# A change to a kernel

A Trainium2 kernel in raw Bass for eight cores. Each change is traced through the code before it is run; then its result is given, and at the end why.

## The inputs

From the reference program:

~~~python
D_MODEL = 1024
BATCH = 8
SEQ = 2048
DEPTH = 4
N_MIXERS = 3
N_A_LAYERS = (DEPTH + 2) // 3
N_B_LAYERS = (DEPTH + 1) // 3
N_C_LAYERS = DEPTH // 3
A_CHUNK = 128
A_GROUPS = 8
A_WIDTH = 3 * D_MODEL
A_GROUP_DIM = A_WIDTH // A_GROUPS
B_WIDTH = D_MODEL
B_WINDOWS = (2, 4, 8, 16)
B_GROUPS = len(B_WINDOWS)
B_GROUP_DIM = B_WIDTH // B_GROUPS
C_WIDTH = D_MODEL
C_KERNEL = 31
MLP_HIDDEN = 4 * D_MODEL
EPS = 1e-6
kernel_name = "interleaved_gmlp_pool_conformer_trunk"
def setup_inputs(seed: int = 0) -> dict:
    key = jax.random.key(seed)
    ks = iter(jax.random.split(key, 32))
    def nrm(shape, scale):
        return jax.random.normal(next(ks), shape, jnp.float32) * scale
    def gain(shape, noise=0.05):
        return 1.0 + nrm(shape, noise)
    na, nb, nc = N_A_LAYERS, N_B_LAYERS, N_C_LAYERS
    return {
        "x": nrm((BATCH, SEQ, D_MODEL), 1.0),
        "norm_mix": gain((DEPTH, D_MODEL)),
        "norm_mlp": gain((DEPTH, D_MODEL)),
        "norm_final": gain((D_MODEL,)),
        "a_w_in": nrm((na, D_MODEL, 2 * A_WIDTH), D_MODEL ** -0.5),
        "a_b_in": nrm((na, 2 * A_WIDTH), 0.01),
        "a_vn_g": gain((na, A_WIDTH)),
        "a_vn_b": nrm((na, A_WIDTH), 0.01),
        "a_w_s": nrm((na, A_GROUPS, A_CHUNK, A_CHUNK), A_CHUNK ** -0.5),
        "a_b_s": gain((na, A_GROUPS, A_CHUNK), 0.1),
        "a_w_out": nrm((na, A_WIDTH, D_MODEL), A_WIDTH ** -0.5),
        "b_w_in": nrm((nb, D_MODEL, B_WIDTH), D_MODEL ** -0.5),
        "b_w_grp": nrm((nb, B_GROUPS, B_GROUP_DIM, B_GROUP_DIM), B_GROUP_DIM ** -0.5),
        "b_b_grp": nrm((nb, B_GROUPS, B_GROUP_DIM), 0.01),
        "b_scale": gain((nb, B_WIDTH), 0.1),
        "b_w_out": nrm((nb, B_WIDTH, D_MODEL), B_WIDTH ** -0.5),
        "c_w_in": nrm((nc, D_MODEL, 2 * C_WIDTH), D_MODEL ** -0.5),
        "c_w_dw": nrm((nc, C_KERNEL, C_WIDTH), C_KERNEL ** -0.5),
        "c_b_dw": nrm((nc, C_WIDTH), 0.01),
        "c_ln_g": gain((nc, C_WIDTH)),
        "c_ln_b": nrm((nc, C_WIDTH), 0.01),
        "c_w_out": nrm((nc, C_WIDTH, D_MODEL), C_WIDTH ** -0.5),
        "m_w1": nrm((DEPTH, D_MODEL, MLP_HIDDEN), D_MODEL ** -0.5),
        "m_w2": nrm((DEPTH, MLP_HIDDEN, D_MODEL), MLP_HIDDEN ** -0.5),
    }
~~~

## The kernel

This version passes the check below. Parts that the changes do not touch are left out, as marked.

~~~python
import numpy as np
from contextlib import ExitStack
import concourse.bass as bass
import concourse.mybir as mybir
from concourse.bass_utils import run_bass_kernel_spmd
F32 = mybir.dt.float32
F32R = mybir.dt.float32r
BF16 = mybir.dt.bfloat16
AF = mybir.ActivationFunctionType
ALU = mybir.AluOpType
DSIZE = {F32: 4, F32R: 4, BF16: 2}
D = 1024
KC = 8
AW = 3072
ACJ = 24
HID = 4096
EPS = 1e-6
# ... lines 18 to 46 left out
def build_pvec(inp):
    pv = np.zeros((128, NPCOL), dtype=np.float32)
    def put(name, v):
        c = _cols(v)
        pv[:, PCOLS[name]:PCOLS[name] + c.shape[1]] = c
# ... lines 52 to 60 left out
    put("b_scale", inp["b_scale"][0])
    pv[:, PCOLS["c_mask"]:PCOLS["c_mask"] + 8] = np.arange(128)[:, None] % 8 == np.arange(8)[None, :]
# ... lines 63 to 68 stand in the diff
        self.lo, self.hi = lo, hi
        self.w = set()
        self.r = set()
        self.subs = []
        self.dead = False
        if lo is not None:
            keep = []
            for o in Res.live:
                if o.lo < hi and lo < o.hi:
                    self.r |= o.used()
                    o.kill()
                    if o.lo < lo:
                        keep.append(Res._rest(o, o.lo, lo))
                    if o.hi > hi:
                        keep.append(Res._rest(o, hi, o.hi))
                else:
                    keep.append(o)
            keep.append(self)
            Res.live = keep
    def used(self):
        u = self.w | self.r
        for x in self.subs:
            u |= x.used()
        return u
    def kill(self):
        self.dead = True
        for x in self.subs:
            x.kill()
    @staticmethod
    def _rest(o, lo, hi):
        n = Res()
        n.lo, n.hi, n.r, n.dead = lo, hi, o.used(), True
        return n
    def split(self, n):
        l = []
        for _ in range(n):
            x = Res()
            x.w, x.r = set(self.w), set(self.r)
            l.append(x)
        self.subs += l
        return l
class Lazy:
    def __init__(self, bank, f):
        self.bank, self.f = bank, f
    def get(self):
        return self.f(self.bank.phys)
class Bank(Res):
    def __init__(self):
        super().__init__()
        self.refs = []
        self.phys = None
    def v(self, f=lambda t: t[:]):
        return Lazy(self, f)
def _r(a):
    return a.get() if isinstance(a, Lazy) else a
def I(_method, *args, **kwargs):
# ... lines 125 to 130 stand in the diff
class Sched:
    ENGS = ("pe", "act", "dve", "pool", "sp")
# ... lines 133 to 143 left out
    def op(self, eng, fns, rd=(), wr=(), cost=0.1, dma=None, nbytes=0, table=None, after=(), tag="", port=False):
# ... lines 145 to 147 left out
        o.i, o.eng, o.fns, o.cost, o.dma, o.nbytes, o.table, o.tag = len(self.ops), eng, fns, cost, dma, nbytes, table, tag
        o.port = port or (eng == "pool" and dma is None)
# ... lines 150 to 186 left out
        order = {e: [] for e in self.ENGS}
# ... lines 188 to 277 left out
        self.order = order
        self.total = max(o.end for o in ops)
    def emit(self, block, banks):
# ... lines 281 to 331 left out
        def play(eng):
            def body(e):
# ... lines 334 to 337 left out
                for lst, o in plan[eng]:
# ... lines 339 to 345 left out
                    o.fns[-1](e).then_inc(sems[o.pos], 1 if o.dma is None else 16)
# ... lines 347 to 359 left out
def c_pe(n, cols=512):
    return n * (cols * 0.4167 + 1.5) * 1e-3 if cols >= 256 else n * 0.06
# ... lines 362 to 375 stand in the diff
    NT = S // 512
    nc = bass.Bass("TRN2", target_bir_lowering=False)
    es = ExitStack()
    Res.live = []
    sc = Sched(nc, es)
    kinds = sorted(set(l % 3 for l in layers))
    dram = {}
    def din(name, shape):
        dram[name] = nc.dram_tensor(name, list(shape), F32, kind="ExternalInput").ap()
# ... lines 385 to 396 left out
    if 2 in kinds:
# ... lines 398 to 400 left out
        din("c_b_dw", (D,))
        din("c_w_out", (1, 2, 128, 4096))
# ... lines 403 to 409 stand in the diff
    used = {}
    def place(name, shape, dt, off, nres):
        used[name] = used.get(name, 0) + 1
# ... lines 413 to 416 left out
    def pers(name, shape, dt, nres=1):
        t, rs, size = place(name, shape, dt, cur[0], nres)
        cur[0] += (size + 31) // 32 * 32
        return t, rs
    X_OFF = cur[0]
    xT, x_r = pers("xT", (128, KC, S), F32, KC * NT)
    x_part = {}
    def xr(kc, tt, cs=slice(0, 512)):
        return x_part[(kc, tt, cs.start)] if cs.stop - cs.start < 512 else x_r[kc * NT + tt]
# ... lines 426 to 430 left out
    pv, (pv_res,) = pers("pv", (128, NPCOL), F32)
    onesr, (onesr_res,) = pers("onesr", (128, 128), F32R)
# ... lines 433 to 440 stand in the diff
        sqb.append((t, nc.alloc_sbuf_tensor_at(f"sqr{i}", [128, 512], F32R, offset=r.lo), r))
    sacc, (sacc_r,) = pers("sacc", (128, 512), F32)
    acc1, (acc1_r,) = pers("acc", (128, 512), F32R)
    rsb = [pers(f"rs{i}", (128, 512), F32) for i in range(2)]
    Z0 = cur[0]
    def zone(name, shape, dt, off, nres=1):
        return place(name, shape, dt, Z0 + off, nres)[:2]
    def xzone(name, shape, dt, off, nres=1):
# ... lines 449 to 452 left out
    last_load = [None]
    w_ops = []
    def take_slot():
        i = ring_n[0] % NSLOT
        ring_n[0] += 1
        return ring[i]
    def load_w(name, idx, blk, view, after=(), parts=1):
        a, b = view
        t, r, key = take_slot()
        n = a * b // parts
        rs = r.split(parts) if parts > 1 else [r]
        for i in range(parts):
            last_load[0] = sc.op("pool", I("dma_start", out=t[:, i * n:(i + 1) * n], in_=dram[name][idx, blk, :, i * n:(i + 1) * n],
                                           max_dma_last_dim=8192), wr=[rs[i]], cost=0.95,
                                 dma=key if i == 0 else sc.dma_key(f"{name}_{idx}_{blk}_{i}"), nbytes=512 * n, after=after[i] if parts > 1 and after else after, tag="load")
            w_ops.append(last_load[0])
        return t[:, 0:a * b].rearrange("p (a b) -> p a b", a=a), rs if parts > 1 else r
    def sp_dma(name, out, in_, rd=(), wr=(), nbytes=0, after=()):
        return sc.op("sp", I("dma_start", out=out, in_=in_), rd=rd, wr=wr, cost=0.06, dma=sc.dma_key(name),
                     nbytes=nbytes, after=after, tag=name)
    sp_dma("params", pv[:], dram["pvec"], wr=[pv_res], nbytes=128 * NPCOL * 4)
    first_x = []
    def load_x(tt, qs=range(4), after=()):
# ... lines 476 to 481 left out
        for tt in range(1, NT):
            load_x(tt)
    sc.op("dve", I("memset", onesf[:], 1.0), wr=[onesf_res])
    sc.op("dve", I("tensor_scalar", out=onesr[:], in0=onesf[:], scalar1=1.0 / D, scalar2=None, op0=ALU.mult),
          rd=[onesf_res], wr=[onesr_res])
# ... lines 487 to 509 stand in the diff
              rd=rd + [eps_res], wr=wr, cost=c_act(n), table="lnexp", tag="ln")
        sc.op("act", I("activation", out=out, in_=out, func=AF.Exp, scale=-0.5), wr=wr, cost=c_act(n), table="lnexp", tag="exp")
# ... lines 512 to 514 left out
    def warm(n, after=()):
        bk = Bank()
        sc.op("pe", [MM(bk.v(lambda t: t[:, 0:128]), sel[:], sel[:], True, True) for _ in range(n)], rd=[sel_res], wr=[bk], cost=c_pe(n, 128),
              after=after, tag="warm")
    def rms(tt, dst=None, mode="pool", cs=slice(0, 512), after=()):
# ... lines 520 to 523 left out
        bk = Bank()
# ... lines 525 to 550 left out
    def scale_x(kc, tt, gcol, out, wr, eng):
        if eng == "act":
            return sc.op("act", I("activation", out=out, in_=xs(kc, tt), func=AF.Copy, scale=pv[:, gcol + kc:gcol + kc + 1]),
                  rd=[xr(kc, tt), pv_res], wr=wr, cost=c_act(), tag="xg")
# ... lines 555 to 659 stand in the diff
            self.gcol = PCOLS[f"norm_mix{l}"]
            self.bucol, self.vgcol, self.vbcol = PCOLS[f"a_bu{ia}"], PCOLS[f"a_vng{ia}"], PCOLS[f"a_vnb{ia}"]
            self.h = [None] * NT
# ... lines 663 to 671 stand in the diff
            wmb, (wmb_r,) = self.wmb = zone("a_wmb", (128, 8, 128), BF16, SM_OFF + 12 * KB)
            ws, (ws_r,) = zone("a_ws", (128, 8, 128), F32, off)
# ... lines 674 to 680 left out
            for half in range(2):
# ... lines 682 to 684 left out
                for cj in range(half * 12, half * 12 + 12):
                    g = cj // 3
                    j = g - half * 4
# ... lines 688 to 700 stand in the diff
                xv_r = [Res(X_OFF + vp * 4 * S + 4096 + c * 1024, X_OFF + vp * 4 * S + 5120 + c * 1024) for c in range(4) for vp in range(6)]
            def vr(tt, c, vp):
# ... lines 703 to 866 left out
            for tt in range(NT):
                if not first or tt not in (pair or (0,)):
                    for vp in range(6):
# ... lines 870 to 877 stand in the diff
                USP(tt)
# ... lines 879 to 881 left out
                elif pair and tt == 1:
                    load_x(2, (3,), after=last_sp)
# ... lines 884 to 889 stand in the diff
        def __init__(self, l):
            self.gcol = PCOLS[f"norm_mix{l}"]
            self.h = [None] * NT
            self.rs = {}
# ... lines 894 to 914 stand in the diff
                sc.op("act", I("activation", out=wgs[:, k, :], in_=wg[:, k, :], func=AF.Copy, scale=pv[:, bscol + k:bscol + k + 1]),
                      rd=[wg_r, pv_res], wr=[wgs_r[k]], cost=c_act(256), tag="wgs")
# ... lines 917 to 932 left out
            for hh in range(2):
                w_, wr_ = wo[hh]
                for j in range(4):
                    dc = hh * 4 + j
                    sc.op("pe", [MM(bk.v(lambda t, dc=dc: t[:, 2 * dc:2 * dc + 2]), w_[:, ec, j * 128:(j + 1) * 128], bp[:, ec, :],
# ... lines 938 to 961 stand in the diff
                hT, hr = h[tt]
                for hh in range(2):
                    w_, wr_ = load_w("b_w_in", 0, hh, (8, 512))
# ... lines 965 to 981 left out
            def P(tt):
                for g in range(4):
# ... lines 984 to 986 left out
                    for c in range(2):
                        ini, ri = (0.0, []) if tt == 0 else (carry[:, g, c:c + 1], [ca_r[g]])
                        sc.op("dve", I("tensor_tensor_scan", out=src[:, c, :], data0=t[:, c, 16:W], data1=t[:, c, 16 - wn:W - wn],
                                       initial=ini, op0=ALU.add, op1=ALU.subtract), rd=[tr] + ri, wr=[sr[c]], cost=1.15, port=True,
                              tag="scan")
# ... lines 992 to 998 stand in the diff
                    if tt == 0:
# ... lines 1000 to 1006 left out
            def S2(tt):
                for dc in range(KC):
                    bk = Bank()
                    hh = dc // 4
                    for half in ((0, 1, 2, 3),):
                        order = [(g, kk) for g in half for kk in range(2)]
                        sc.op("pe", [MM(bk.v(), wf[:, 2 * g + kk, dc * 128:(dc + 1) * 128], pl[(tt, g)][0][:, kk, :],
                                        g == 0 and kk == 0, g == 3 and kk == 1) for g, kk in order],
                              rd=[wf_r[2 * (2 * g + kk) + hh] for g, kk in order] + [pl[(tt, g)][1][kk] for g, kk in order],
                              wr=[bk], cost=c_pe(8), tag="S2")
# ... lines 1017 to 1022 stand in the diff
                    if h[tt + 1] is None:
                        self.norm(tt + 1)
# ... lines 1025 to 1030 stand in the diff
    class MixC:
        def __init__(self, l):
            self.gcol = PCOLS[f"norm_mix{l}"]
# ... lines 1034 to 1061 stand in the diff
            E += 128 + 1920
            mv, mv_r = zone("c_mv", (128, 16, 2), F32, E, 16)
# ... lines 1064 to 1090 left out
            def proj(Q, c0, nc_, s, w, wr_, yb, yr):
                bk = Bank()
# ... lines 1093 to 1107 stand in the diff
                    inv_sqrt(rr[:], crms_bk.v(lambda t: t[:, 0:32]), [crms_bk], [rr_r], 32)
                if Q == 0 and s < CRMS[-1]:
# ... lines 1110 to 1114 left out
            early = []
# ... lines 1116 to 1172 left out
            def ur(i, q):
                u_r = ub[i][1]
# ... lines 1175 to 1182 stand in the diff
            cms = {}
            built = {}
            def build(i, j):
                Q = stages[i][0]
                built[(i, j)] = taps(*units[i][j], *cms[Q], "dve" if j % 4 == 3 or i > 2 and j % 2 else "pool")
            for i, (Q, c0, nc_) in enumerate(stages):
                if c0 == 0:
                    w, wr_ = load_w("c_w_in", 0, Q, (8, 512))
# ... lines 1191 to 1230 left out
                bn(3, q)
# ... lines 1232 to 1238 stand in the diff
            for kc in range(3, KC):
                for tt in range(NT):
# ... lines 1241 to 1305 left out
            for qg in range(4):
# ... lines 1307 to 1311 left out
                for dc in range(0 if qg else 5, KC):
                    bk = Bank()
                    cwo(qg, dc, bk, 0, KC)
# ... lines 1315 to 1322 stand in the diff
    sc.dma_key("out")
    def store(tt, cs=slice(0, 512)):
        n = cs.stop - cs.start
        rs = None
        if final:
            rs = rms(tt, None, "pe" if n == 128 else "dve" if tt == NT - 2 else "pool", cs)
        parts = n < 512
# ... lines 1330 to 1334 left out
        def end():
            k = KC // 2 if n == 128 else 2
            for k0 in range(0, KC, k):
                rr = [xr(kc, tt, cs) for kc in range(k0, k0 + k)]
                x_ = xT[:, k0:k0 + k, tt * 512 + cs.start:tt * 512 + cs.stop]
                if final and parts:
                    sc.op("dve", I("tensor_tensor", out=x_, in0=x_, in1=rs[0].unsqueeze(1).broadcast_to([128, k, n]), op=ALU.mult),
                          rd=[rs[1]], wr=rr, cost=c_dve(k * n), port=True, tag="fin")
                elif final:
                    for kc in range(k0, k0 + k):
                        sc.op("dve", I("scalar_tensor_tensor", out=xs(kc, tt), in0=xs(kc, tt), scalar=pv[:, gain_f + kc:gain_f + kc + 1],
                                       in1=rs[0], op0=ALU.mult, op1=ALU.mult), rd=[rs[1], pv_res], wr=[xr(kc, tt)],
                              cost=c_dve(n), port=True, tag="fin")
                sc.op("sp", I("dma_start", out=out_d[tt, :, k0:k0 + k, cs], in_=x_), rd=rr, cost=0.06, dma="out", nbytes=128 * 4 * k * n,
                      tag="out")
        return end
    mixers = []
# ... lines 1352 to 1361 stand in the diff
    sc.schedule()
# ... lines 1363 to 1369 left out
def tiles(w, rows, cols):
    L, K, N = w.shape
    w = w.reshape(L, K // (128 * rows), rows, 128, N // cols, cols).transpose(0, 4, 1, 3, 2, 5)
    return w.reshape(L, -1, 128, rows * cols)
def in_maps_for(inp, x_shards, layers, final):
    f = lambda k: np.asarray(inp[k], dtype=np.float32)
    kinds = set(l % 3 for l in layers)
    shared = {"pvec": build_pvec(inp)}
# ... lines 1378 to 1387 left out
    if 2 in kinds:
# ... lines 1389 to 1392 left out
        for s in range(16):
            for j in range(3):
                for q in range(16):
                    lag = 16 * j + q - s
                    if 0 <= lag < CK:
                        taps[s, :, :, j, q] = wdw[CK - 1 - lag].reshape(128, 8).T
        shared["c_taps"] = taps.reshape(1, 128, 4, 32 * 48).transpose(0, 2, 1, 3)
# ... lines 1400 to 1407 stand in the diff
        m = dict(shared)
# ... lines 1409 to 1420 left out
~~~

## The check

Each version is built for the chip and then run in the instruction-level simulator with its race detector on. The run must end, and the outputs must be finite and agree with the reference within bounds. A version can fail by a data race, a semaphore race, a deadlock, NaN or inf, wrong values, a read of memory that it has not written, or a refusal by the build. The simulator fills memory that was never written with NaN and refuses most reads of bytes that still belong to an earlier tile.

## Change 1, to the kernel above

~~~diff
--- before.py
+++ after.py
@@ -63,6 +63,7 @@
     put("c_lng", inp["c_ln_g"][0])
     put("c_lnb", inp["c_ln_b"][0])
     return pv
+KORDER = (0, 4, 1, 5, 2, 6, 3, 7)
 class Res:
     live = []
     def __init__(self, lo=None, hi=None):
@@ -125,6 +126,8 @@
     return lambda e: getattr(e, _method)(*[_r(a) for a in args], **{k: _r(v) for k, v in kwargs.items()})
 def MM(out, lhsT, rhs, start, stop):
     return I("matmul", out, lhsT=lhsT, rhs=rhs, start=start, stop=stop)
+def MORE(out, lhsT, rhs, start, stop):
+    return I("matmul", out, lhsT=lhsT, rhs=rhs, start=start, stop=stop, skip_group_check=True)
 class Op:
     __slots__ = ("i", "eng", "fns", "deps", "cost", "dma", "nbytes", "banks", "table", "users", "left",
                  "ready", "start", "end", "pos", "val", "know", "tag", "port")
@@ -362,14 +365,14 @@
 def c_act(n=512):
     return 0.19 + n / 1250.0
 def c_dve(n=512, mode=1):
-    return 0.09 + n / (960.0 * mode)
+    return 0.155 + n / (960.0 * mode)
 def c_pool(n=512):
     return 0.2 + n / 400.0
 NSLOT = 5
 SLOT_ELEMS = 4096
 NSQ = 3
 KB = 1024
-HT_OFF = 54 * KB
+HT_OFF = 0
 SM_OFF = 70 * KB
 def build_program(S, layers, final):
     assert S % 512 == 0
@@ -403,7 +406,7 @@
         x_spill = nc.dram_tensor("x_spill", [NT, 128, 5, 512], F32, kind="Internal").ap()
     if layers:
         din("m_w1", (4, 8, 128, 4096))
-        din("m_w2", (4, 8, 128, 4096))
+        din("m_w2", (4, 16, 128, 2048))
     out_d = nc.dram_tensor("out", [NT, 128, KC, 512], F32, kind="ExternalOutput").ap()
     top = nc.sbuf_usable_end
     cur = [(nc.sbuf_base + 31) // 32 * 32]
@@ -433,8 +436,9 @@
     onesf, (onesf_res,) = pers("onesf", (128, 128), F32)
     ones1, (ones1_res,) = pers("ones1", (128, 128), F32R)
     sel, (sel_res,) = pers("sel", (128, 128), BF16)
-    epst, (eps_res,) = pers("epst", (128, 1), F32)
-    mhalf, (mh_res,) = pers("mhalf", (128, 4), F32)
+    small, (eps_res,) = pers("small", (128, 24), F32)
+    epst, mhalf, invc = small[:, 0:1], small[:, 4:8], small[:, 8:24]
+    mh_res, invc_r = Res(), Res()
     sqb = []
     for i in range(NSQ):
         t, (r,) = pers(f"sq{i}", (128, 512), F32)
@@ -487,23 +491,24 @@
     sc.op("dve", I("tensor_copy", out=ones1[:], in_=onesf[:]), rd=[onesf_res], wr=[ones1_res])
     sc.op("dve", I("memset", sel[:], 0.0), wr=[sel_res])
     sc.op("dve", I("memset", sel[0:1, :], 1.0), wr=[sel_res])
-    sc.op("dve", I("memset", epst[:], EPS), wr=[eps_res])
-    sc.op("pool", I("memset", mhalf[:], -0.5), wr=[mh_res])
+    sc.op("dve", I("memset", epst, EPS), wr=[eps_res])
+    sc.op("pool", I("memset", mhalf, -0.5), wr=[mh_res])
     rbn = [0]
     sqn = [0]
     def next_sq():
         sqn[0] += 1
         return sqb[sqn[0] % NSQ]
-    def sum_squares(tt, acc, acc_r, eng="pool", after=(), cs=slice(0, 512)):
+    def sum_squares(tt, acc, acc_r, eng="pool", after=(), cs=slice(0, 512), order=range(KC), run=None):
         n = cs.stop - cs.start
-        for kc in range(KC):
-            sq, sq_r = (sacc, sacc_r) if kc == 0 else next_sq()[::2]
+        run, run_r = run or (sacc, sacc_r)
+        for k, kc in enumerate(order):
+            sq, sq_r = (run, run_r) if k == 0 else next_sq()[::2]
             sc.op("act", I("activation", out=sq[:, cs], in_=xs(kc, tt)[:, cs], func=AF.Square),
                   rd=[xr(kc, tt, cs)], wr=[sq_r], cost=c_act(n), after=after, tag="sq")
-            if kc:
-                last = kc == KC - 1
-                sc.op(eng, I("tensor_tensor", out=acc[:, cs] if last else sacc[:, cs], in0=sacc[:, cs], in1=sq[:, cs], op=ALU.add),
-                      rd=[sq_r, sacc_r] if last else [sq_r], wr=[acc_r if last else sacc_r],
+            if k:
+                last = k == KC - 1
+                sc.op(eng, I("tensor_tensor", out=acc[:, cs] if last else run[:, cs], in0=run[:, cs], in1=sq[:, cs], op=ALU.add),
+                      rd=[sq_r, run_r] if last else [sq_r], wr=[acc_r if last else run_r],
                       cost=c_pool(n) if eng == "pool" else c_dve(n), port=True, tag="sqadd")
     def inv_sqrt(out, in_, rd, wr, n):
         sc.op("act", I("activation", out=out, in_=in_, func=AF.Ln, bias=epst[:, 0:1], scale=1.0),
@@ -555,105 +560,198 @@
         else:
             sc.op("dve", I("tensor_scalar", out=out, in0=xs(kc, tt), scalar1=pv[:, gcol + kc:gcol + kc + 1],
                            scalar2=None, op0=ALU.mult), rd=[xr(kc, tt), pv_res], wr=wr, cost=c_dve(512, 1.4), port=True, tag="xg")
-    def rmsnorm(tt, gcol, hT, hr, mode="pool", rs=None, after=()):
+    def rmsnorm_steps(tt, gcol, hT, hr, mode="pool", rs=None, after=(), order=range(KC)):
         rs, rs_r = rs or rms(tt, None, mode, after=after)
-        for kc in range(KC):
+        yield
+        for k, kc in enumerate(order):
             sc.op("dve", I("scalar_tensor_tensor", out=hT[:, kc, :], in0=xs(kc, tt),
                            scalar=pv[:, gcol + kc:gcol + kc + 1], in1=rs, op0=ALU.mult, op1=ALU.mult),
                   rd=[xr(kc, tt), rs_r, pv_res], wr=[hr[kc]], cost=c_dve(), port=True, tag="hT")
+            if k % 2:
+                yield
+    def run_all(steps):
+        for _ in steps or ():
+            pass
+    def rmsnorm(*args, **kwargs):
+        run_all(rmsnorm_steps(*args, **kwargs))
     def add_to_x(dc, tt, bk, cs=slice(0, 512)):
         sc.op("dve", I("tensor_tensor", out=xs(dc, tt)[:, cs], in0=bk.v(lambda t, cs=cs: t[:, cs]), in1=xs(dc, tt)[:, cs], op=ALU.add),
               rd=[bk], wr=[xr(dc, tt, cs)], cost=c_dve(cs.stop - cs.start), tag="xadd")
     def mix_h(i):
         return zone(f"hT{i}", (128, KC, 512), BF16, HT_OFF + 8 * KB * (i % 2), KC)
-    PLACES = {0: ((0, 8, 16, 30), (24, 26, 28, 38), (70, 74, 40), (78, 80, 82)),
-              1: ((54, 0, 8, 32), (50, 40, 42, 44), (46, 66), (52, 62, 64)),
-              2: ((0, 8, 16, 24), (46, 48, 50, 52), (32, 36, 62), (40, 42, 44))}
-    def mlp(l, after_tile, mode, last, setup):
+    H_BLK = 4
+    POOL_OFF = 32 * KB
+    POOL_N = 53
+    def c_fast(n=512):
+        return 0.09 + n / 1900.0
+    def mlp(l, nxt, last):
         gcol = PCOLS[f"norm_mlp{l}"]
-        p_h, p_rs, p_a, p_rl = PLACES[l % 3]
-        hT, aT, rl, rst, w = [], [], [], [], {}
-        def prep(tt):
-            hT.append(zone(f"mh{tt}", (128, KC, 512), BF16, p_h[tt] * KB, KC))
-            h, hr = hT[tt]
-            rst.append(zone(f"mrs{tt}", (128, 512), F32, p_rs[tt] * KB))
-            for kc in range(KC):
-                scale_x(kc, tt, gcol, h[:, kc, :], [hr[kc]], "dve" if kc % 2 else "act")
-            rms(tt, (rst[tt][0][:], rst[tt][1][0]), mode[tt])
-        def load(fb):
-            w[fb] = (load_w("m_w1", l, fb, (8, 512)),
-                     load_w("m_w2", l, fb, (4, 1024)))
-        def W1(fb, tt):
-            if fb == 0:
-                prep(tt)
-            if not aT:
-                rl.append(zone("rl0", (128, 512), F32, p_rl[0] * KB))
-                rl.extend(zone(f"rl{j}", (128, 512), F32, p_rl[j] * KB) for j in (1, 2))
-            if len(aT) <= an[0] < len(p_a):
-                aT.append(zone(f"aT{an[0]}", (128, 4, 512), BF16, p_a[an[0]] * KB, 4))
-            if fb not in w:
-                load(fb)
-            wa, wr_ = w[fb][0]
-            a, ar = act_of[(fb, tt)] = aT[an[0] % (3 if fb >= n_one else 2)]
-            an[0] += 1
-            h, hr = hT[tt]
-            for fc in range(4):
+        raw_first = l % 3 == 2
+        h, rst, A, w1 = {}, {}, {}, {}
+        first = [True]
+        pn = [22]
+        rsx_ = []
+        def tile():
+            off = POOL_OFF + pn[0] % POOL_N * KB
+            pn[0] += 1
+            t, (r,) = zone("m_t", (128, 512), BF16, off)
+            return t, r
+        def prep(tt, mode):
+            if raw_first and tt < 2:
+                h[tt] = mix_h4(tt)
+                hT, hr = h[tt]
+                for kc in range(KC):
+                    scale_x(kc, tt, gcol, hT[:, kc, :], [hr[kc]], "dve" if kc % 2 else "act")
+                rst[tt] = rms(tt, None, mode)
+                yield
+            else:
+                if tt == 2:
+                    rsx_.append(zone("m_rsx", (128, 512), F32, POOL_OFF + POOL_N * KB))
+                rs = rms(tt, (rsx_[0][0][:], rsx_[0][1][0]) if tt >= 2 else None, mode)
+                yield
+                h[tt] = mix_hall(tt) if l % 3 == 1 else mix_h4(tt)
+                yield from rmsnorm_steps(tt, gcol, *h[tt], rs=rs)
+        def G1(p, b, i):
+            if i % 2 == 0:
+                w1[(p, b, i // 2)] = load_w("m_w1", l, b * 2 + i // 2, (32, 128))
+            w, wr_ = w1[(p, b, i // 2)]
+            for n, t in ((0, 1), (1, 1), (0, 0), (1, 0)):
+                tt = 2 * p + t
+                hT, hr = h[tt]
                 bk = Bank()
-                for k0, k1 in ((0, 6), (6, 7), (7, 8)) if l % 3 == 2 and (fb, tt) == (0, 0) else ((0, 8),):
-                    w1_op[0] = sc.op("pe", [MM(bk.v(), wa[:, kc, fc * 128:(fc + 1) * 128], h[:, kc, :], kc == 0, kc == KC - 1)
-                                            for kc in range(k0, k1)], rd=[wr_] + hr[k0:k1], wr=[bk], cost=c_pe(k1 - k0), tag="W1")
-                r, (rr,) = rl[rn[0] % 3]
-                rn[0] += 1
-                sc.op("dve", I("scalar_tensor_tensor", out=r[:], in0=bk.v(), scalar=0.0, in1=rst[tt][0][:],
-                               op0=ALU.max, op1=ALU.mult), rd=[bk, rst[tt][1][0]], wr=[rr], cost=c_dve(), tag="relu")
-                sc.op("act", I("activation", out=a[:, fc, :], in_=r[:], func=AF.Square), rd=[rr], wr=[ar[fc]],
-                      cost=c_act(), tag="sqr")
-        def W2(fbs, tt, parts=((0, 512),)):
-            for p0, p1 in parts:
-                cs = slice(p0, p1)
-                for dc in range(KC):
-                    bk = Bank()
-                    for j, fb in enumerate(fbs):
-                        wb, wr_ = w[fb][1]
-                        a, ar = act_of[(fb, tt)]
-                        sc.op("pe", [MM(bk.v(lambda t, cs=cs: t[:, cs]), wb[:, fc, dc * 128:(dc + 1) * 128], a[:, fc, cs],
-                                        j == 0 and fc == 0, j == len(fbs) - 1 and fc == 3) for fc in range(4)],
-                              rd=[wr_] + ar, wr=[bk], cost=c_pe(4, p1 - p0), tag="W2")
-                    add_to_x(dc, tt, bk, cs)
-                while ends:
-                    ends.pop()()
-                if 7 in fbs:
-                    end = after_tile(tt, cs) if len(parts) > 1 else after_tile(tt)
-                    if end:
-                        ends.append(end)
-        an, rn, act_of, ends, w1_op = [0], [0], {}, [], [None]
-        n_one = 8 if l % 3 == 1 else 6
-        one = [(fb, tt) for fb in range(n_one) for tt in range(NT)]
-        W1(0, 0)
-        for i, (fb, tt) in enumerate(one):
-            if i + 1 < len(one):
-                W1(*one[i + 1])
-            elif n_one < 8:
-                an[0] = 2
-                W1(6, 0)
-            W2((fb,), tt)
-            if setup and (fb, tt) == (2, 0):
-                setup(HT_OFF, [w1_op[0]])
-        if n_one < 8:
-            load(7)
-            for tt in range(NT):
-                W1(7, tt)
-                if tt + 1 < NT:
-                    W1(6, tt + 1)
-                if last and tt == NT - 1:
-                    cuts = ((0, 256), (256, 384), (384, 512))
+                for k0, k1 in ((0, 6), (6, 7), (7, 8)) if raw_first and first[0] else ((0, KC),):
+                    sc.op("pe", [MM(bk.v(), w[:, (i % 2 * 2 + n) * KC + kc, :], hT[:, kc, :], kc == 0, kc == KC - 1)
+                                 for kc in range(k0, k1)], rd=[wr_] + hr[k0:k1], wr=[bk], cost=c_pe(k1 - k0), tag="W1")
+                if tt in rst:
+                    sc.op("dve", I("scalar_tensor_tensor", out=bk.v(), in0=bk.v(), scalar=0.0, in1=rst[tt][0],
+                                   op0=ALU.max, op1=ALU.mult), rd=[rst[tt][1]], wr=[bk], cost=c_dve(), tag="relu")
+                else:
+                    sc.op("act", I("activation", out=bk.v(), in_=bk.v(), func=AF.Relu), wr=[bk], cost=c_act(), tag="relu")
+                a, ar = A[(p, b, i, "A%d%d" % (t + 1, n + 1))] = tile()
+                sc.op("act", I("activation", out=a[:], in_=bk.v(), func=AF.Square), rd=[bk], wr=[ar], cost=c_act(), tag="sqr")
+            first[0] = False
+        def comb(out, o_r, x, x_r, y, y_r, op):
+            sc.op("dve", I("tensor_tensor", out=out, in0=x, in1=y, op=op), rd=[r for r in (x_r, y_r) if r is not o_r], wr=[o_r],
+                  cost=c_fast(), port=True, tag="comb")
+        def sums(p, b, i):
+            def get(k):
+                return A[(p, b, i, k)]
+            def put(k, x, y, op, to=None):
+                t, r = A[(p, b, i, k)] = to or tile()
+                comb(t[:], r, get(x)[0][:], get(x)[1], get(y)[0][:], get(y)[1], op)
+            put("S1", "A21", "A22", ALU.subtract)
+            put("m2", "A11", "S1", ALU.subtract)
+            put("m3", "A21", "A11", ALU.subtract, get("A21"))
+            put("n4", "A12", "m2", ALU.subtract)
+        def load2(b, d, plain=False):
+            t, r, key = take_slot()
+            last_load[0] = sc.op("pool", I("dma_start", out=t[:, 0:2048], in_=dram["m_w2"][l, b * 4 + d], max_dma_last_dim=8192), wr=[r],
+                                 cost=0.95, dma=key, nbytes=512 * 2048, tag="load")
+            w_ops.append(last_load[0])
+            v = {k: t[:, j * 512:(j + 1) * 512] for j, k in enumerate(("W11", "W12", "W21", "W22", "T1", "n2", "T4"))}
+            vr = dict(zip(v, r.split(7)))
+            if not plain:
+                comb(v["T1"], vr["T1"], v["W12"], vr["W12"], v["W11"], vr["W11"], ALU.subtract)
+                comb(v["W12"], vr["W12"], v["W22"], vr["W22"], v["W12"], vr["W12"], ALU.add)
+                comb(v["n2"], vr["n2"], v["W22"], vr["W22"], v["T1"], vr["T1"], ALU.add)
+                comb(v["T4"], vr["T4"], v["W21"], vr["W21"], v["n2"], vr["n2"], ALU.subtract)
+            return {k: v[k].rearrange("p (i c) -> p i c", i=4) for k in v}, vr
+        def G2(p, b, d):
+            w, wr_ = load2(b, d)
+            x11, x12, x21, x22 = ((d, 2 * p), (d + 4, 2 * p), (d, 2 * p + 1), (d + 4, 2 * p + 1))
+            a, f, e, g = Bank(), Bank(), Bank(), Bank()
+            def prod(bk, ak, wk, start, outs):
+                mm = MM if start else MORE
+                ts = [A[(p, b, i, ak)] for i in range(H_BLK)]
+                sc.op("pe", [mm(bk.v(), w[wk][:, i, :], ts[i][0][:], start and i == 0, i == H_BLK - 1) for i in range(H_BLK)],
+                      rd=[wr_[wk]] + [r for _, r in ts], wr=[bk], cost=c_pe(4), tag="W2")
+                for dc, tt in outs:
+                    add_to_x(dc, tt, bk)
+            prod(a, "A11", "W11", True, [x11])
+            prod(f, "A12", "W21", True, [x11])
+            prod(e, "m3", "W12", True, [x22])
+            prod(a, "m2", "n2", False, [x21])
+            prod(g, "n4", "W22", True, [x12])
+            prod(e, "A22", "T4", False, [x21])
+            prod(a, "S1", "T1", False, [x12, x22])
+        def plain_block(p, b):
+            ws = [load2(b, d, True) for d in range(4)]
+            for t in range(2):
+                tt = 2 * p + t
+                parts = ((0, 512),)
+                if t:
+                    parts = ((0, 256), (256, 384), (384, 512))
                     for dc in range(KC):
                         rs = xr(dc, tt).split(3)
-                        x_part.update(((dc, tt, c[0]), r) for c, r in zip(cuts, rs))
-                    W2((6, 7), tt, cuts)
-                    ends.pop()()
-                else:
-                    W2((6, 7), tt)
+                        x_part.update(((dc, tt, c[0]), r) for c, r in zip(parts, rs))
+                for p0, p1 in parts:
+                    cs = slice(p0, p1)
+                    for dc in range(KC):
+                        bk = Bank()
+                        w, wr_ = ws[dc % 4]
+                        for n in range(2):
+                            wk = f"W{n + 1}{dc // 4 + 1}"
+                            ts = [A[(p, b, i, "A%d%d" % (t + 1, n + 1))] for i in range(H_BLK)]
+                            sc.op("pe", [MM(bk.v(lambda v, cs=cs: v[:, cs]), w[wk][:, i, :], ts[i][0][:, cs], n == 0 and i == 0,
+                                            n == 1 and i == H_BLK - 1) for i in range(H_BLK)],
+                                  rd=[wr_[wk]] + [r for _, r in ts], wr=[bk], cost=c_pe(4, p1 - p0), tag="W2")
+                        add_to_x(dc, tt, bk, cs)
+                    while ends:
+                        ends.pop()()
+                    ends.append(nxt(tt, cs) if t else nxt(tt))
+            ends.pop()()
+        ends = []
+        work = []
+        def step(n=1):
+            for _ in range(n):
+                if work and next(work[0], work) is work:
+                    work.pop(0)
+        def gen_store(tt):
+            end = nxt(tt)
+            yield
+            end()
+        early = [prep(tt, "pool") for tt in range(2)]
+        yield early
+        for e in early:
+            run_all(e)
+        pipe = [(p, b) for p in range(2) for b in range(4)]
+        for i in range(H_BLK):
+            G1(0, 0, i)
+            sums(0, 0, i)
+        for j, (p, b) in enumerate(pipe):
+            more = j + 1 < len(pipe)
+            if (p, b) == (0, 0):
+                work.extend(prep(tt, "pool") for tt in (2, 3))
+            if (p, b) == (1, 0):
+                work.extend(gen_store(tt) if last else nxt.after_steps(tt) for tt in (0, 1))
+            while (p, b) == (0, 3) and work:
+                step()
+            for i in range(H_BLK):
+                plain = last and not more
+                if more and i < H_BLK - 1:
+                    G1(*pipe[j + 1], i)
+                if not plain:
+                    G2(p, b, i)
+                elif i == 0:
+                    while work:
+                        step()
+                    plain_block(p, b)
+                if more:
+                    if i == H_BLK - 1:
+                        G1(*pipe[j + 1], i)
+                    if not (last and j + 2 == len(pipe)):
+                        sums(*pipe[j + 1], i)
+                step()
+        while work:
+            step()
+        if not last and nxt:
+            for tt in (2, 3):
+                run_all(nxt.after_steps(tt))
+    def mix_h4(tt):
+        return zone(f"mh{tt}", (128, KC, 512), BF16, 8 * KB * tt, KC)
+    hall = nc.alloc_sbuf_tensor_at("hall", [128, KC, S], BF16, offset=Z0)
+    def mix_hall(tt):
+        return hall[:, :, tt * 512:(tt + 1) * 512], [Res(Z0 + kc * 2 * S + tt * 1024, Z0 + kc * 2 * S + tt * 1024 + 1024) for kc in range(KC)]
     class MixA:
         def __init__(self, l, ia):
             self.ia = ia
@@ -663,9 +761,10 @@
         def norm(self, tt, after=(), mode="pool"):
             self.h[tt] = mix_h(tt)
             rmsnorm(tt, self.gcol, *self.h[tt], mode=mode, after=after)
-        def after_tile(self, tt):
+        def after_steps(self, tt):
             if tt == 0:
-                self.norm(tt)
+                self.h[tt] = mix_h(tt)
+                yield from rmsnorm_steps(tt, self.gcol, *self.h[tt])
         def setup(self, off, after=()):
             ia = self.ia
             Sm, S_r = self.S = zone("a_S", (128, ACJ, 128), F32, SM_OFF, ACJ)
@@ -688,13 +787,13 @@
                     sc.op("dve", I("scalar_tensor_tensor", out=Sm[:, cj, :], in0=bk.v(lambda t, j=j: t[:, j * 128:(j + 1) * 128]),
                                    scalar=pv[:, self.vbcol + cj:self.vbcol + cj + 1], in1=bs[:, g, :], op0=ALU.mult, op1=ALU.add),
                           rd=[bk, bs_r, pv_res], wr=[S_r[cj]], cost=c_dve(128), tag="S")
-        def body(self, first):
+        def body(self, first, early):
             ia, h = self.ia, self.h
-            v, v_r = zone("a_v", (128, 4, AW), BF16, 0, 24)
-            bvb, bv_r = zone("a_bvb", (128, AW), BF16, 24 * KB, 6)
+            v, v_r = zone("a_v", (128, 4, AW), BF16, 22 * KB, 24)
+            bvb, bv_r = zone("a_bvb", (128, AW), BF16, 16 * KB, 6)
             st, st_r = zone("a_st", (128, 2, 4, 6, 6), F32, SM_OFF + 14 * KB, 48)
             sm, sm_r = zone("a_sm", (128, 2, 4, 4), F32, SM_OFF + 14 * KB + 1152, 8)
-            UOFF = 30 * KB
+            UOFF = 46 * KB
             pair = (0, 1) if first and NT >= 4 else ()
             if pair:
                 xb = xT[:].bitcast(BF16)
@@ -870,8 +969,7 @@
                         V(tt, vp, load_v(vp))
                     ST(tt)
                 if tt == 0:
-                    if first:
-                        self.setup(UOFF, after=third[:1])
+                    self.setup(UOFF, after=third[:1])
                     uT, u_r = zone("a_uT", (128, ACJ, 512), BF16, UOFF, ACJ)
                 if pair and tt == 0:
                     ST(1)
@@ -884,6 +982,9 @@
                     mid = lambda after: self.norm(2, after=after, mode="dve")
                 elif tt + 1 < NT:
                     self.norm(tt + 1, after=[late_u[0]])
+                else:
+                    for e in early:
+                        run_all(e)
                 WO(tt, mid)
     class MixB:
         W = 528
@@ -894,21 +995,24 @@
         def norm(self, tt):
             self.h[tt] = mix_h(tt)
             rmsnorm(tt, self.gcol, *self.h[tt], rs=self.rs.get(tt))
-        def after_tile(self, tt):
+        def after_steps(self, tt):
             if tt < 2:
-                self.norm(tt)
+                self.h[tt] = mix_h(tt)
+                yield from rmsnorm_steps(tt, self.gcol, *self.h[tt])
             else:
-                t, (r,) = zone(f"b_rs{tt}", (128, 512), F32, (50 + 2 * (tt - 2)) * KB)
+                t, (r,) = zone(f"b_rs{tt}", (128, 512), F32, (66 + 2 * (tt - 2)) * KB)
                 self.rs[tt] = rms(tt, (t[:], r), "pool" if tt == 2 else "dve")
+                yield
         def setup(self, off):
             bgcol, bscol = PCOLS["b_bgrp"], PCOLS["b_scale"]
             self.wf = zone("b_wf", (128, KC, 1024), BF16, SM_OFF, KC * 2)
             self.cb = zone("b_cb", (128, KC), F32, SM_OFF + 16 * KB)
             wf, wf_r = self.wf
             cb, (cb_r,) = self.cb
-            wgs, wgs_r = zone("b_wgs", (128, KC, 256), BF16, off, KC)
-            bp, (bp_r,) = zone("b_bp", (128, KC, 2), BF16, off + 4 * KB)
-            bf, (bf_r,) = zone("b_bf", (128, 3, KC), F32, off + 4 * KB + 32)
+            wgs, wgs_r, _ = take_slot()
+            wgs, wgs_r = wgs[:, 0:2048].rearrange("p (k c) -> p k c", k=KC), wgs_r.split(KC)
+            bp, (bp_r,) = zone("b_bp", (128, KC, 2), BF16, off)
+            bf, (bf_r,) = zone("b_bf", (128, 3, KC), F32, off + 32)
             wg, wg_r = load_w("b_w_grpT", 0, 0, (8, 256))
             wo = [load_w("b_w_out", 0, hh, (8, 512)) for hh in range(2)]
             for k in range(KC):
@@ -938,24 +1042,22 @@
                                     ec == 0, ec == KC - 1) for ec in range(KC)], rd=[wr_, bp_r], wr=[bk], cost=c_pe(8, 128), tag="cb")
             sc.op("dve", I("tensor_reduce", out=cb[:], in_=bk.v(lambda t: t[:, 0:16].rearrange("p (a b) -> p a b", b=2)),
                            axis=mybir.AxisListType.X, op=ALU.add), rd=[bk], wr=[cb_r], tag="cb")
-        def body(self, first):
+        def body(self, first, early):
             W = self.W
             h = self.h
             if first:
                 for tt in range(NT):
-                    self.after_tile(tt)
-            self.setup(45 * KB)
-            wf, wf_r = self.wf
-            cb, (cb_r,) = self.cb
+                    run_all(self.after_steps(tt))
             NP = 6
-            pext = [zone(f"b_px{i}", (128, 2, W), F32, 2 * W * 4 * i) for i in range(NP)]
-            o = 2 * W * 4 * NP
+            pext = [zone(f"b_px{i}", (128, 2, W), F32, 16 * KB + 2 * W * 4 * i) for i in range(NP)]
+            o = 16 * KB + 2 * W * 4 * NP
             win = [zone(f"b_w{i}", (128, 2, 512), F32, o + 4 * KB * i, 2) for i in range(3)]
             o += 12 * KB
-            pool_ = [zone(f"b_pl{i}", (128, 2, 512), BF16, o + 2 * KB * i, 2) for i in range(4)]
+            pool_ = [zone(f"b_pl{i}", (128, 2, 512), BF16, o + 2 * KB * i, 2) for i in range(6)]
+            o += 4 * KB
             fix = zone("b_fx", (128, 2, 16), F32, o + 8 * KB)
             carry, ca_r = zone("b_ca", (128, 4, 2), F32, o + 8 * KB + 128, 4)
-            assert o + 8 * KB + 160 <= 45 * KB
+            assert o + 8 * KB + 160 <= 65 * KB + 256
             pw = {}
             pl = {}
             def S1(tt):
@@ -992,7 +1094,7 @@
                     if tt + 1 < NT:
                         sc.op("act", I("activation", out=carry[:, g, :], in_=src[:, :, 511], func=AF.Copy), rd=sr, wr=[ca_r[g]],
                               cost=0.2, tag="carry")
-                    po, po_r = pool_[g]
+                    po, po_r = pool_[(tt * 4 + g) % 6]
                     pl[(tt, g)] = (po, po_r)
                     sc.op("dve", I("scalar_tensor_tensor", out=po[:], in0=src[:], scalar=1.0 / wn, in1=t[:, :, 16:W],
                                    op0=ALU.mult, op1=ALU.subtract), rd=sr + [tr], wr=po_r, cost=c_dve(1024), port=True, tag="pooled")
@@ -1017,6 +1119,9 @@
                     sc.op("dve", I("scalar_tensor_tensor", out=xs(dc, tt), in0=bk.v(), scalar=cb[:, dc:dc + 1], in1=xs(dc, tt),
                                    op0=ALU.add, op1=ALU.add), rd=[bk, cb_r], wr=[xr(dc, tt)], cost=c_dve(), tag="xadd")
             S1(0)
+            self.setup(65 * KB + 256)
+            wf, wf_r = self.wf
+            cb, (cb_r,) = self.cb
             P(0)
             for tt in range(NT):
                 if tt + 1 < NT:
@@ -1025,6 +1130,11 @@
                     S1(tt + 1)
                     if tt + 2 < NT and h[tt + 2] is None:
                         self.norm(tt + 2)
+                if tt in (1, 2):
+                    next(early[tt - 1])
+                elif tt == 3:
+                    for e in early:
+                        run_all(e)
                 S2(tt)
                 if tt + 1 < NT:
                     P(tt + 1)
@@ -1034,28 +1144,31 @@
             self.started = False
         def start(self):
             self.started = True
-            hh = [zone(f"c_h{i}", (128, 4, S), BF16, o * KB, 4) for i, o in enumerate((70, 16))]
-            self.h = [hh[kc // 4][0][:, kc % 4, :] for kc in range(KC)]
-            self.hr = [hh[kc // 4][1][kc % 4].split(NT) for kc in range(KC)]
+            self.hr = [[None] * NT for kc in range(KC)]
             _, r, _ = take_slot()
             self.acc = nc.alloc_sbuf_tensor_at("c_acc", [128, S], F32R, offset=r.lo)
             self.acc_r = r.split(NT)
-        def after_tile(self, tt):
+        def after_steps(self, tt):
             if not self.started:
                 self.start()
-            h = self.h
-            xg = [scale_x(kc, tt, self.gcol, h[kc][:, tt * 512:(tt + 1) * 512], [self.hr[kc][tt]], "act") for kc in range(KC)]
-            if tt < NT - 1:
-                sum_squares(tt, self.acc[:, tt * 512:(tt + 1) * 512], self.acc_r[tt])
-            else:
-                sum_squares(tt, self.acc[:, tt * 512:(tt + 1) * 512], self.acc_r[tt], "dve", after=[xg[5]])
+            h, hr = mix_hall(tt)
+            xg = []
+            for j, kc in enumerate(KORDER):
+                self.hr[kc][tt] = hr[kc]
+                xg.append(scale_x(kc, tt, self.gcol, h[:, kc, :], [hr[kc]], "act"))
+                if tt < 2 and j % 2:
+                    yield
+            acc = self.acc[:, tt * 512:(tt + 1) * 512]
+            sum_squares(tt, acc, self.acc_r[tt], "dve" if tt == NT - 1 else "pool", order=KORDER,
+                        run=(rsb[0][0], rsb[0][1][0]) if tt == NT - 1 else None)
             sp_dma(f"spill{tt}", x_spill[tt], xT[:, 3:8, tt * 512:(tt + 1) * 512], rd=[xr(kc, tt) for kc in range(3, 8)],
                    nbytes=128 * 5 * 2048)
-        def body(self, first):
+            yield
+        def body(self, first, early):
             if first:
                 for tt in range(NT):
-                    self.after_tile(tt)
-            h = [t.rearrange("p (n s) -> p s n", s=16) for t in self.h]
+                    run_all(self.after_steps(tt))
+            h = hall[:].rearrange("p k (n s) -> p k s n", s=16)
             E = 48 * KB
             rr, (rr_r,) = zone("c_r", (128, 32), F32, E)
             st, st_r = zone("c_st", (128, 16, 5, 6), F32, E + 128, 16)
@@ -1093,15 +1206,16 @@
                 norms = Q == 0 and s in CRMS
                 cut = ((0, 6), (6, 7), (7, 8)) if Q == 0 and s < 7 and not norms else ((0, 8),)
                 for k0, k1 in cut:
-                    fns = [MM(bk.v(lambda t: t[:, 0:2 * nc_]), h[kc][:, s, :],
-                              w[:, kc, :].rearrange("p (a c) -> p a c", a=2)[:, :, c0:c0 + nc_], kc == 0, kc == KC - 1)
-                           for kc in range(k0, k1)]
-                    rd, wr = [wr_] + [x for kc in range(k0, k1) for x in self.hr[kc]], [bk]
+                    fns = [MM(bk.v(lambda t: t[:, 0:2 * nc_]), h[:, kc, s, :],
+                              w[:, kc, :].rearrange("p (a c) -> p a c", a=2)[:, :, c0:c0 + nc_], kc == KORDER[0], kc == KORDER[-1])
+                           for kc in KORDER[k0:k1]]
+                    rd, wr = [wr_] + [x for kc in KORDER[k0:k1] for x in self.hr[kc]], [bk]
                     if norms:
                         n = CRMS.index(s) * 8
                         fns = [f for ab in zip(crms_fns[n:n + 8], fns) for f in ab]
                         rd, wr = rd + self.acc_r + [onesr_res], [bk, crms_bk]
-                    last_pe[0] = sc.op("pe", fns, rd=rd, wr=wr, cost=c_pe(k1 - k0, 2 * nc_) + 0.8 * norms, tag="cproj")
+                    last_pe[0] = sc.op("pe", fns, rd=rd, wr=wr, cost=c_pe(k1 - k0, 2 * nc_) + 0.8 * norms, after=crms if Q or s > 6 else (),
+                                       tag="cproj")
                     if norms:
                         crms.append(last_pe[0])
                 if norms and s == CRMS[-1]:
@@ -1175,8 +1289,8 @@
                 return u_r[q >= 4::2] if i == len(stages) - 1 else u_r
             def bn(i, q):
                 sc.op("dve", I("bn_stats", out=st[:, q, i, :], in_=ub[i][0][:, q, :]), rd=ur(i, q), wr=[st_r[q]], cost=c_dve(stages[i][2]), tag="cbn")
-            y[0] = zone("c_y0", (128, 32, 16, 8), BF16, 0, 4)
-            U_OFF = (0, 32, 54, 16)
+            y[0] = zone("c_y0", (128, 32, 16, 8), BF16, 70 * KB, 4)
+            U_OFF = (32, 54, 70, 0)
             stages = [(0, 0, 256), (1, 0, 256), (2, 0, 256), (3, 0, 192), (3, 192, 64)]
             units = [[(k, b) for k in range(c0 // 64, (c0 + nc_) // 64) for b in range(2)] for Q, c0, nc_ in stages]
             yt = yt_r = None
@@ -1232,7 +1346,7 @@
             warm(16, [last_pe[0]])
             u, (u_r,) = zone("c_u3b", (128, 16, 64), F32, U_OFF[3] * KB, 1)
             ub.append((u, u_r.split(4)))
-            zb = [zone(f"c_z{i}", (128, 4, 1024), BF16, (70 + 8 * i) * KB, 16) for i in range(2)]
+            zb = [zone(f"c_z{i}", (128, 4, 1024), BF16, (16 + 8 * i) * KB, 16) for i in range(2)]
             for j in range(2):
                 conv(4, *units[4][j], built[(4, j)], yt, yt_r)
             warm(48, [last_pe[0]])
@@ -1315,8 +1429,6 @@
                     cadd(qg, dc, bk)
             for b in norm_bufs:
                 b.r |= lent.used()
-    invc, (invc_r,) = pers("invc", (128, 16), F32)
-    Z0 = cur[0]
     for j in range(16):
         sc.op("pool", I("memset", invc[:, j:j + 1], 1.0 / (j + 1)), wr=[invc_r])
     gain_f = PCOLS["norm_final"]
@@ -1352,10 +1464,10 @@
     for l in layers:
         mixers.append(MixA(l, l // 3) if l % 3 == 0 else MixB(l) if l % 3 == 1 else MixC(l))
     for li, l in enumerate(layers):
-        mixers[li].body(li == 0)
         nxt = mixers[li + 1] if li + 1 < len(layers) else None
-        modes = {0: ("pool",) * 4, 1: ("dve", "dve", "dve", "pool"), 2: ("dve", "pool", "pool", "pool")}
-        mlp(l, nxt.after_tile if nxt else store, modes[l % 3], nxt is None, nxt.setup if isinstance(nxt, MixA) else None)
+        chan = mlp(l, nxt or store, nxt is None)
+        mixers[li].body(li == 0, next(chan))
+        run_all(chan)
     if not layers:
         for tt in range(NT):
             store(tt)()
@@ -1400,8 +1512,10 @@
         shared["c_b_dw"] = f("c_b_dw")[0]
         shared["c_w_out"] = tiles(f("c_w_out"), 8, 512)
     if layers:
-        shared["m_w1"] = tiles(f("m_w1"), 8, 512)
-        shared["m_w2"] = tiles(f("m_w2"), 4, 1024)
+        w1 = f("m_w1").reshape(-1, KC, 128, 4, 2, 2, 2, 128).transpose(0, 3, 5, 2, 6, 4, 1, 7)
+        shared["m_w1"] = w1.reshape(-1, 8, 128, 4096)
+        w2 = f("m_w2").reshape(-1, 4, 2, 4, 128, 2, 4, 128).transpose(0, 1, 6, 4, 2, 5, 3, 7)
+        shared["m_w2"] = w2.reshape(-1, 16, 128, 2048)
     shared = {k: np.ascontiguousarray(v) for k, v in shared.items()}
     maps = []
     for x in x_shards:
~~~

### Trace

1. Hunks in order.
- `KORDER` is new. `MORE` is a matmul with `skip_group_check=True`. `c_dve` has a new cost. `HT_OFF` goes from 54 KB to 0.
- `m_w2` becomes (4,16,128,2048). `epst`, `mhalf` and `invc` share one tile, `small`.
- `sum_squares` gains `order` and `run`. `rmsnorm` becomes a generator.
- `mlp` is rewritten: a 53 KB pool of 1 KB tiles at 32 KB, seven products per 2x2 block, four PSUM banks per `G2`, ring slots through `load_w` and `load2`.
- `hall` aliases Z0..Z0+32 KB.
- MixA zones move and `setup` always runs in `body`. MixB zones move, `wgs` takes a ring slot, and there are six pooled tiles.
- MixC writes into `hall`, and its sums of squares go to a ring slot from generator steps. U and z offsets move.
- The main loop drives `chan`. The host packs `m_w1` and `m_w2` anew.

2. `small` is 24 columns: eps 0, mhalf 4:8, invc 8:24. These are disjoint, and `mh_res` and `invc_r` are separate Res objects. Each memset precedes its readers in program order. Closed.

3. Are the seven products right? `S1`=A21-A22, `m2`=A11-A21+A22, `m3`=A21-A11, `n4`=A12-m2. On the weight side `T1`=W12-W11, W12 becomes W12+W22, `n2`=W22+W12-W11, `T4`=W21-n2.
- x21 gets a=(A11W11+m2·n2) and e=(m3·(W12+W22)+A22·T4). The A11 terms cancel, which leaves A21W11+A22W21.
- x12 gets a+S1·T1 and n4·W22, which is A11W12+A12W22.
- x22 gets the first e and the last a, which is A21W12+A22W22.
- x11 is direct.
`T1` reads W12 before W12 is overwritten, and `m3` overwrites A21 after `S1` has read it. The algebra holds.

4. PSUM. `prod(a, "m2", "n2", False, ...)` adds to a bank whose first group started with `start=True`. The Trainium skill's PSUM page says a matmul without the first flag accumulates where the bit is set, and VectorE reads leave the bits alone. Each later product has `wr=[bk]` after the `add_to_x` that reads it. The DVE and ACT relu writes into PSUM are fp32. This is sound.

5. Tile pool. A block makes 4 A tiles plus S1, m2 and n4 per i, so 28. Before `G2(p,b,3)` the next block has made three groups, 21 tiles. 28+21=49, under 53. The following `G1(...,3)` takes 4, reaching 53, and its sums come after the last reader. For the last block `sums` is skipped, so `plain_block` finds A21 intact.

6. MixB space: pext 16384..41728, win to 54016, six pooled tiles to 66304, fix and carry to 66464, `bp` at 66816, b_rs2 at 67584. No overlap. At tt==3 `mix_hall(0)` and `mix_hall(1)` take 0..32 KB; `P(3)` has been emitted at tt=2, so pext is finished, and the pooled tiles lie above 54016. Closed.

7. Total space. The highest zone byte is now `m_rsx`, 85 KB + 2 KB = 87 KB. The printed persistent tiles are xT 65536, onesr/onesf/ones1 1536, sel 256, small 96, sq 6144, sacc and acc 4096, rs 4096. Five ring slots of 4096 bf16 add 40960. That sums to 122720, and 89088 more gives 211808, plus pv. NPCOL and the base are left out, so the total cannot be formed; it looks close to 208 KiB (212992) and is not shown to exceed it.

8. `self.setup(UOFF, after=third[:1])` now also runs when not first. Where `third` is bound is left out. No finding can rest on it.

9. `rst[0]` and `rst[1]` for layer 2 sit in the two `rsb` buffers. `rms` for tt 2 and 3 goes to `m_rsx`. The next users of `rsb` come at (1,0), after all `G1(0,...)`. Closed.

10. Ring slots: which owner keeps one past five further takes? `take_slot` is `i = ring_n[0] % NSLOT`, with NSLOT 5, and nothing reserves a slot. `MixC.start` does `_, r, _ = take_slot()` and lays `c_acc` (2048 fp32, the whole 8 KB slot) at `r.lo`. Before, `after_tile` for tile 0 ran at fb 7, whose weights were already loaded, so no MLP load followed. Now `work.extend(... nxt.after_steps(tt) for tt in (0, 1))` runs at (1,0), and the first `step()` at the end of i=0 runs `start()`.

11. Loads after that take, in layer 1's mlp; call the acc slot number n.
- (1,0): i=1 `G2` n+1; i=2 `G1` n+2, `G2` n+3; i=3 `G2` n+4.
- (1,1): i=0 `G1(1,2,0)` calls `load_w("m_w1", ...)` as n+5, the same slot as acc. Then `G2` n+6.
- The fifth `step()` follows. Steps 1 to 4 were the four yields of `if tt < 2 and j % 2`, so this one runs `sum_squares` for tile 0, whose last pool add writes acc bytes 0..2047.
So the add writes over m_w1 weights that `G1(1,2,0)` and the later `G1(1,2,1)` read.

12. Does a dependency order these? `self.acc_r = r.split(NT)` copied `w` and `r` at `start()`. A sub Res has no parent link, so load n+5 and the PE reads, recorded on `r`, are not in `acc_r[0]`. The pool add waits only for stale users and its own squares chain on tile 0, whose x was final after (0,3). Nothing printed makes it wait for the DMA of n+5 or for the PE reads. Pool program order does not complete a DMA: the Trainium skill's DMA page says only the full semaphore count shows that data has landed. How `op` treats a parent write over split children is left out; it might assert on a dead child.

13. Following to the end: acc for tile 1 is written at step 11, (1,2) i=2. Loads continue as n+16 at (1,2) i=3 and n+17..n+20 in (1,3). n+20 is the acc slot again: `load2` puts 4096 bytes there and its combs extend to 7168. Tiles 2 and 3 are summed afterwards, but the sums for tiles 0 and 1 are gone when MixC reads `self.acc_r`. Even with perfect ordering, the norms of 1024 tokens and part of W1 would be wrong.

14. MixB's `wgs` slot: three loads follow (`b_w_grpT`, two `b_w_out`) before its use ends in `setup`. Fewer than five, so it is safe.

15. Weighing. The ring collision of steps 10 to 13 is certain on every schedule. It should show first as an unordered pool write against the weight DMA and the PE reads of that slot. Wrong values come behind it, and a dead-resource assertion in unseen code is the other possibility. The forecast is a data race.

Verdict before the run: it fails with a data race (chance of passing: 7 in 100).

### Result

The version failed with a data race.

~~~text
RaceCondition: Single-core race (core 0)
WRITE(c_acc_488) without proper synchronization with prior op WRITE(ring2_46) that updates D_ring2 to 528, but this WRITE only waited on D_ring2 >= 512. The prior op is SDMA packets on SWDGE queue 0 (qPoolDynamic) engines 0,1,2,3,4,5,6,7,8,9,10,11,12,13,14,15 (#168 on engine 0).
Prior Instruction I-1852 :  PL DMACopy out=[dt.bfloat16@ring2_46_set:[[4096, 128], [2048, 2], [1, 2048]]] in=[dt.float32@m_w1_set+6291456:[[4096, 128], [2048, 2], [1, 2048]]] queue=qPoolDynamic mode=Copy oob_is_err=True cce_op=AluOpType.bypass single_packet=False ant_dge_precooked=False  update:S[D_ring2]+=16
Current Instruction I-1854 :  PL TensorTensor out=[dt.float32r@c_acc_488_set:[[2048, 128], [1, 512]]] in=[dt.float32@sacc_61_set:[[512, 128], [1, 512]], dt.float32@sq2_59_set:[[512, 128], [1, 512]]] op=AluOpType.add  update:S[E_pool]++1
~~~

## Trying a fix

Steps 10 to 12 found it. `c_acc_488` is `start()`'s slot; `m_w1_set+6291456` is block 12, `G1(1,2,0)`'s load, which raises `D_ring2` to 528 while the add waited for 512. The slot must be taken after the last load, and `split` must inherit its children's users.

~~~diff
--- before.py
+++ after.py
@@ -105,5 +105,5 @@
         for _ in range(n):
             x = Res()
-            x.w, x.r = set(self.w), set(self.r)
+            x.w, x.r = set(self.w), self.used()
             l.append(x)
         self.subs += l
@@ -1146,7 +1146,11 @@
             self.started = True
             self.hr = [[None] * NT for kc in range(KC)]
+        def take_acc(self):
             _, r, _ = take_slot()
             self.acc = nc.alloc_sbuf_tensor_at("c_acc", [128, S], F32R, offset=r.lo)
             self.acc_r = r.split(NT)
+            for t in range(2):
+                sc.op("dve", I("tensor_copy", out=self.acc[:, t * 512:(t + 1) * 512], in_=rsb[t][0][:]), rd=[rsb[t][1][0]],
+                      wr=[self.acc_r[t]], cost=c_dve(), port=True, tag="acccopy")
         def after_steps(self, tt):
             if not self.started:
@@ -1159,7 +1163,12 @@
                 if tt < 2 and j % 2:
                     yield
-            acc = self.acc[:, tt * 512:(tt + 1) * 512]
-            sum_squares(tt, acc, self.acc_r[tt], "dve" if tt == NT - 1 else "pool", order=KORDER,
-                        run=(rsb[0][0], rsb[0][1][0]) if tt == NT - 1 else None)
+            if tt < 2:
+                sum_squares(tt, rsb[tt][0], rsb[tt][1][0], order=KORDER)
+            else:
+                if tt == 2:
+                    self.take_acc()
+                acc = self.acc[:, tt * 512:(tt + 1) * 512]
+                sum_squares(tt, acc, self.acc_r[tt], "dve" if tt == NT - 1 else "pool", order=KORDER,
+                            run=(rsb[0][0], rsb[0][1][0]) if tt == NT - 1 else None)
             sp_dma(f"spill{tt}", x_spill[tt], xT[:, 3:8, tt * 512:(tt + 1) * 512], rd=[xr(kc, tt) for kc in range(3, 8)],
                    nbytes=128 * 5 * 2048)
~~~

Tiles 0 and 1 now sum into the idle `rsb` buffers and are copied once the MLP's loads are emitted, so no MLP load reuses the slot. That slot last held a `load2` tile whose readers sit on children; `split` now passes them on, for `wgs` too. No bytes are added. Likely risks are the left-out `op` and `rms` lines, and faults in MixC or layer 3 that the race hid, such as `third` in the moved `setup`. Chance of passing: 57 in 100.

The patched version passed the check.

In the run the race detector found nothing unordered in the patched version, and its outputs agree with the reference (it was not run on a chip). It cures the fault: tiles 0 and 1 keep their early sums in `rsb`, and the ring slot is taken only after layer 1's last load. The price is two `tensor_copy` operations and `rsb` held until then. The `split` hunk, which reaches `wgs` too, was not run alone and is not proven needed.

## Why change 1 failed

The deciding rule is in the code: `split` copies the parent's users once, and a child never learns of users that the parent gains later. `take_slot` reserves nothing, so only the count of later takes protects a borrowed slot.

A neighbouring rule runs the other way: the old `split` also left out reads recorded on the parent's earlier children. No run shows a race from that alone, and mending it alone would not add a load issued later.

A chip would be harmed as well: the slot also holds live weights, and the Trainium skill's DMA page says that only the full semaphore count shows that data has landed (not run). In the first kernel `after_tile` came with fb 7, after the last MLP load, so no load of that block followed the borrowing.

The trace in hindsight. The trace's forecast was right, by the true cause; steps 10 to 12 decided it. One clause of step 11 is false: the add for tile 0 writes bytes 0..2047 of the slot, which are the weights for i=0, n=0. `G1(1,2,0)` reads them, but `G1(1,2,1)` reads only from byte 4096 on. Step 13 is therefore wrong that part of W1 would be spoilt even with perfect ordering: in program order `G1(1,2,0)` reads its weights before the add, so only the lost sums would remain. Step 13's counts hold: tile 1's sum comes at (1,2) i=2 and the slot is reused at n+20. Its lost sums were never run; the patched version lacks that fault because no layer 1 load follows the taking of the slot. Step 14 counted only later takes and did not ask whether `wgs_r.split(KC)` inherits reads recorded on children of the slot's former owner. It did not, and the patch adds them. Steps 7, 8 and 12 named left-out lines. The failing run shows that the build accepted the space and that no dead-resource assertion came before the race, and the pass shows that the moved `setup` with `third` does no harm in the check.

To carry over. When a change moves a long-lived buffer that borrows a ring slot to an earlier point, count the slot takes between the borrowing and the last use against the ring's length, and check whether its dependency record, a copy made at `split`, can see later owners and the reads recorded on earlier children.
